# A change to a kernel

A Trainium2 kernel in Tile. Each change is traced through the code before it is run; then its result is given, and at the end why.

## The inputs

From the reference program:

~~~python
D_MODEL = 1024
BATCH = 1
SEQ = 512
DEPTH = 2
GRID_W = 64
CTX_LEN = 256
CHUNK = 128
A_GROUPS = 4
A_W = D_MODEL // 2
A_GROUP_DIM = A_W // A_GROUPS
B_HEAD_DIM = 64
B_W = D_MODEL // 2
B_HEADS = B_W // B_HEAD_DIM
WIN_H = 8
WIN_W = 16
MIX_IN = 2 * A_W + 3 * B_W
MIX_OUT = A_W + B_W
CONV_K = 31
CONV_W = D_MODEL
FFN = 4 * D_MODEL
N_EVEN = (DEPTH + 1) // 2
N_ODD = DEPTH // 2
EPS = 1e-6
NEG = -1e30
kernel_name = "hybrid_gmlp_natten_conformer_dit"
_drawn_inputs = setup_inputs
def setup_inputs(seed: int = 0) -> dict:
    key = jax.random.key(seed)
    ks = jax.random.split(key, 24)
    f32 = jnp.float32
    nrm = lambda k, shape, s: jax.random.normal(k, shape, f32) * s
    D = D_MODEL
    return {
        "x": nrm(ks[0], (BATCH, SEQ, D), 1.0),
        "c": nrm(ks[1], (BATCH, D), 1.0),
        "ctx": nrm(ks[2], (BATCH, CTX_LEN, D), 1.0),
        "c_ctx": nrm(ks[3], (D,), 1.0),
        "w_mod": nrm(ks[4], (DEPTH, D, 6 * D), 0.5 * D ** -0.5),
        "b_mod": nrm(ks[5], (DEPTH, 6 * D), 0.02),
        "norm_g": 1.0 + nrm(ks[6], (DEPTH, 2, D), 0.05),
        "w_in": nrm(ks[7], (N_EVEN, D, MIX_IN), D ** -0.5),
        "w_out": nrm(ks[8], (N_EVEN, MIX_OUT, D), MIX_OUT ** -0.5),
        "ln_v_g": 1.0 + nrm(ks[9], (N_EVEN, A_W), 0.05),
        "w_sp": nrm(ks[10], (N_EVEN, A_GROUPS, CHUNK, CHUNK), CHUNK ** -0.5),
        "b_sp": 1.0 + nrm(ks[11], (N_EVEN, A_GROUPS, CHUNK), 0.1),
        "rpb": nrm(ks[12], (N_EVEN, B_HEADS, 2 * WIN_H - 1, 2 * WIN_W - 1), 0.1),
        "w_pw1": nrm(ks[13], (N_ODD, D, 2 * CONV_W), D ** -0.5),
        "b_pw1": nrm(ks[14], (N_ODD, 2 * CONV_W), 0.02),
        "w_dw": nrm(ks[15], (N_ODD, CONV_K, CONV_W), CONV_K ** -0.5),
        "b_dw": nrm(ks[16], (N_ODD, CONV_W), 0.02),
        "ln_c_g": 1.0 + nrm(ks[17], (N_ODD, CONV_W), 0.05),
        "ln_c_b": nrm(ks[18], (N_ODD, CONV_W), 0.02),
        "w_pw2": nrm(ks[19], (N_ODD, CONV_W, D), CONV_W ** -0.5),
        "b_pw2": nrm(ks[20], (N_ODD, D), 0.02),
        "w_ff1": nrm(ks[21], (DEPTH, D, FFN), D ** -0.5),
        "w_ff2": nrm(ks[22], (DEPTH, FFN, D), FFN ** -0.5),
        "final_g": 1.0 + nrm(ks[23], (D,), 0.05),
    }
def setup_inputs(seed=0):
    import zlib
    import numpy as np
    out = dict(_drawn_inputs(seed))
    spreads = {}
    factors = {'ctx': 129.424,
     'ln_v_g': 7.194,
     'b_sp': 3.472,
     'rpb': 52.464,
     'b_pw1': 8.0,
     'b_dw': 8.0,
     'ln_c_g': 6.062,
     'ln_c_b': 28.23,
     'b_pw2': 8.0,
     'c_ctx': 8.0}
    for name, (base, spread) in spreads.items():
        noise = np.random.default_rng([zlib.crc32(name.encode()), seed]).standard_normal(out[name].shape)
        drawn = base * np.exp(spread * noise) if base else spread * noise
        out[name] = __import__('jax').numpy.asarray(drawn.astype(out[name].dtype))
    for name, factor in factors.items():
        out[name] = (out[name] * factor).astype(out[name].dtype)
    return out
~~~

## The kernel

This version passes the check below. Lines that stand in the diff are not repeated here, as marked.

~~~python
# ... lines 1 to 3 stand in the diff
import concourse.tile as tile
from concourse import mybir
from concourse._compat import with_exitstack
F32 = mybir.dt.float32
F32R = mybir.dt.float32r
AF = mybir.ActivationFunctionType
ALU = mybir.AluOpType
AX = mybir.AxisListType
P = 128
D = 1024
KC = D // P
T = 512
TC = 256
H = T // 2
EPS = 1e-6
NEG = -1e30
# ... lines 20 to 25 stand in the diff
V_LNV = V_FG + 8
V_BPW1 = V_LNV + 4
V_WDW = V_BPW1 + 16
V_BDW = V_WDW + 8 * CONV_K
V_LCG = V_BDW + 8
V_LCB = V_LCG + 8
V_BPW2 = V_LCB + 8
# ... lines 33 to 42 stand in the diff
@with_exitstack
def body(ctx: ExitStack, tc: tile.TileContext, I: dict, out: bass.AP):
    nc = tc.nc
    act, dve, pool, pe = nc.scalar, nc.vector, nc.gpsimd, nc.tensor
    cp = ctx.enter_context(tc.tile_pool(name="consts", bufs=1))
    wp = ctx.enter_context(tc.tile_pool(name="weights", bufs=1))
    bp = ctx.enter_context(tc.tile_pool(name="blocks", bufs=1))
    pp = ctx.enter_context(tc.tile_pool(name="psum", bufs=8, space=bass.MemoryType.PSUM))
    uid = [0]
    def nm(s):
        uid[0] += 1
        return f"{s}_{uid[0]}"
    def bank():
        return pp.tile([P, 512], F32, tag="ps", name=nm("ps"))
    def blk(dt=F32, s="b"):
        return bp.tile([P, 512], dt, tag="blk", name=nm(s), bufs=24)
    def slot(dt=F32, cols=512, s="b"):
        return bp.tile([P, cols], dt, tag="tmp", name=nm(s), bufs=6)
    def small(cols=8, s="sm"):
        return bp.tile([P, cols], F32, tag="small", name=nm(s), bufs=24)
    ma = ExitStack()
    mpa = ma.enter_context(tc.tile_pool(name="mixer_a", bufs=1))
    def aslot(dt=F32, s="a"):
# ... lines 66 to 71 stand in the diff
    for k in range(KC):
        if k < 2:
            w = wp.tile([P, 2048], F32, tag="raw", name=nm("raw"), bufs=2)
        else:
# ... lines 76 to 190 stand in the diff
            act.activation(sq, src, AF.Square)
            dve.tensor_tensor(self.acc[:, t0:t1], self.acc[:, t0:t1], sq, op=ALU.add)
        def rstd(self, t0, t1):
            ps = bank()[:, : t1 - t0]
            pe.matmul(ps, ones, self.acc[:, t0:t1], start=True, stop=True)
            sd = slot(cols=t1 - t0, s="sd")
            act.activation(sd, ps, AF.Sqrt, bias=epsc, scale=1.0 / D)
            r = slot(cols=t1 - t0, s="rstd")
            dve.reciprocal(r, sd)
            return r
    def gain(norm, s):
        t = small(8, "gs")
        dve.scalar_tensor_tensor(t, s, 1.0, vcol(V_NG, norm * 8, 8), op0=ALU.add, op1=ALU.mult)
        return t
    def modulated(src, k, r, gs, sh, hi, lo, t0, t1):
        t = slot(cols=t1 - t0, s="t")
        dve.scalar_tensor_tensor(t, src, gs[:, k : k + 1], r, op0=ALU.mult, op1=ALU.mult)
        act.activation(hi, t, AF.Identity, bias=sh[:, k : k + 1])
# ... lines 209 to 230 stand in the diff
        nc.sync.dma_start(t.rearrange("p (a b) -> p a b", b=TC), I["ctxT"][:, k : k + 2, :])
        ctile += [t[:, :TC], t[:, TC:]]
# ... lines 233 to 239 stand in the diff
    for k in range(KC):
        t = blk(F32R, "hc")
        hc.append((t[:, :TC], t[:, TC:]))
        modulated(ctile[k], k, rc, cgs, csh, hc[k][0], hc[k][1], 0, TC)
    def perm(t):
        return t.rearrange("p (b r c) -> p r b c", b=8, r=8)
    def tok(t):
        return t.rearrange("p (r b c) -> p r b c", b=8, r=8)
    q_s, k_s, kc_s, v_s = {}, {}, {}, {}
    def evac_qk(m, ps, t0, t1):
        kind, p_ = m
        if kind == "q":
            for e in range(2):
                t = aslot(s="qt")
                act.activation(perm(t), tok(ps), AF.Copy, scale=kon[:, C_HEAD + e : C_HEAD + e + 1])
                pr = (aslot(F32R, "qh"), aslot(F32R, "ql"))
                split(pr[0], pr[1], t, dve.tensor_copy)
                q_s[2 * p_ + e] = pr
        else:
            t = aslot(s="kt")
            act.copy(perm(t), tok(ps))
            pr = (mslot(F32R, "kh"), mslot(F32R, "kl"))
            split(pr[0], pr[1], t, dve.tensor_copy)
            k_s[p_] = pr
    def ctx_k(p_, w, c):
        ps = bank()[:, :TC]
        for k in range(KC):
            mm3(ps, (w[0][:, k, c : c + P], w[1][:, k, c : c + P]), hc[k], k == 0, k == KC - 1)
        t = mslot(F32R, "kc")
        act.copy(t[:, :TC], ps)
        dve.tensor_tensor(t[:, TC:], ps, t[:, :TC].bitcast(F32), op=ALU.subtract)
        kc_s[p_] = (t[:, :TC], t[:, TC:])
    def evac_v(m, ps, t0, t1):
        t = aslot(s="vt")
        act.copy(perm(t), tok(ps))
        v = mp.tile([P, 7, P], F32, tag="vtok", name=nm("vtok"), bufs=2)
        pa, pb = bank(), bank()
        for i in range(4):
            pe.transpose(pa[:, i * P : (i + 1) * P], t[:, i * P : (i + 1) * P], ident)
        for i in range(3):
            pe.transpose(pb[:, i * P : (i + 1) * P], t[:, i * P + 64 : (i + 1) * P + 64], ident)
        act.copy(v[:, 0:4, :].rearrange("p a b -> p (a b)"), pa)
        act.copy(v[:, 4:7, :].rearrange("p a b -> p (a b)"), pb[:, : 3 * P])
        v_s[m] = v
    vc = [mp.tile([P, 512], F32, tag="vc", name=f"vc{i}", bufs=2) for i in range(2)]
    def ctx_v(i, w):
        for n in range(2):
            ps = bank()[:, :256]
            for k in range(KC):
                hh, hl = hc[k][0][:, n * P : (n + 1) * P], hc[k][1][:, n * P : (n + 1) * P]
                pe.matmul(ps, hh, w[0][:, k, :], start=k == 0, stop=False)
# ... lines 291 to 296 stand in the diff
        for b in range(2):
            nc.sync.dma_start(
                rev[64 * b : 64 * b + 64, :265],
# ... lines 300 to 306 stand in the diff
                dve.tensor_tensor(
                    bt[:, kind, 128 * b : 128 * b + 128].rearrange("p (b r c) -> p b r c", r=8, c=8),
                    ps[:, o : o + 248].rearrange("p (r w) -> p r w", w=31)[:, :, :16].rearrange(
                        "p r (b c) -> p b r c", c=8),
# ... lines 311 to 322 stand in the diff
        sm, pts = {}, {}
        def scores(u):
            j, e = units[u]
            b0 = KSTART[j] // 8
            hd = 2 * p_ + e
            ps = bank()
            qh = tuple(q_s[hd][i][:, j * P : (j + 1) * P] for i in range(2))
            kk = tuple(k_s[p_][i][:, b0 * 64 : b0 * 64 + 256] for i in range(2))
            mm3(ps[:, :256], qh, kk, True, True)
# ... lines 332 to 341 stand in the diff
            dg = mp.tile([P, P], F32, tag="dg", name=nm("dg"), bufs=3)
            dve.tensor_scalar(dg, ident, st[:, 2:3], None, op0=ALU.mult)
            sm[u] = s, dg
        def turn(u):
            s, dg = sm.pop(u)
            pt = bank()
            for i in range(4):
                pe.matmul(pt[:, i * P : (i + 1) * P], s[:, i * P : (i + 1) * P], dg, start=True, stop=True)
            pts[u] = mp.tile([P, 512], F32, tag="pt", name=nm("pt"), bufs=3)
            (dve.tensor_copy if u % 2 else act.copy)(pts[u], pt)
        def weigh(u):
            j, e = units[u]
            b0 = KSTART[j] // 8
            hd = 2 * p_ + e
            ptt = pts.pop(u)
            i0 = b0 // 2 if b0 % 2 == 0 else 4 + b0 // 2
            lv = [v[:, i0 + i, e * 64 : e * 64 + 64] for i in range(2)]
            lv += [vc[n][:, hd * 64 : hd * 64 + 64] for n in range(2)]
            for i in range(4):
                pe.matmul(po[e * 64 : e * 64 + 64, j * P : (j + 1) * P], lv[i],
                          ptt[:, i * P : (i + 1) * P], start=i == 0, stop=i == 3)
# ... lines 363 to 368 stand in the diff
                weigh(u - 4)
            while fillers and done < (u + 1) * nf // 12:
                fillers.pop(0)()
                done += 1
# ... lines 373 to 383 stand in the diff
    for i in range(2):
        w = wtile(w_in[8 + i])
        gemm([(2 * i, w, 0), (2 * i + 1, w, P)], h, evac_v)
        ctx_v(i, w)
        fill(2)
    for p_ in (2, 3):
        def project(e, p_=p_):
            if e == 0:
                wqk[p_] = wtile(w_in[4 + p_])
            w = wqk[p_]
            if e < 2:
                gemm([(("q", "k")[e : e + 1] + (p_,), w, e * P)], h, evac_qk)
            else:
# ... lines 397 to 408 stand in the diff
            fill(1)
        w = wg[i]
        ps = bank()[:, :256]
        for k in range(KC):
            hh, hl = h[k][0][:, n * P : (n + 1) * P], h[k][1][:, n * P : (n + 1) * P]
# ... lines 414 to 441 stand in the diff
        if m % 2 == 0:
# ... lines 443 to 448 stand in the diff
        for n in range(4):
            pe.matmul(ps[:, n * P : (n + 1) * P], gn[n][:, g * P : (g + 1) * P], wsp[:, g, :],
                      start=True, stop=True)
        s = blk(s="sgate")
# ... lines 453 to 459 stand in the diff
        y[4 + p_] = pair(s="y")
        split(y[4 + p_][0], y[4 + p_][1], yb[p_])
    for g in range(4):
        y[g] = pair(s="y")
        split(y[g][0], y[g][1], ya[g])
    mix.close()
    ma.close()
    xp = ctx.enter_context(tc.tile_pool(name="stream", bufs=1))
    x = xp.tile([P, KC, T], F32, name="x")
    xs = [x[:, k, :] for k in range(KC)]
    nc.sync.dma_start(x, I["xT"])
    def residual(gate, ss):
        def evac(m, ps, t0, t1):
            dve.scalar_tensor_tensor(x[:, m, t0:t1], ps, gate[:, m : m + 1], x[:, m, t0:t1],
                                     op0=ALU.mult, op1=ALU.add)
# ... lines 475 to 482 stand in the diff
    ss = SumSq()
    finish_gemm([I["w_out"][i] for i in range(4)], y, residual(mods[(0, 2)], ss),
                ks=[4, 5, 6, 7, 0, 1, 2, 3])
    def mlp(l, h, filln):
        nonlocal ss
        ss = SumSq()
        gate = mods[(l, 5)]
        ff = ExitStack()
        fp = ff.enter_context(tc.tile_pool(name=f"hidden{l}", bufs=1))
        hid = {}
        def evac1(m, ps, t0, t1):
            g, i = m
            if (g, i) not in hid:
                hid[(g, i)] = tuple(fp.tile([P, T], F32R, tag="hid", name=nm("hid"), bufs=32) for _ in range(2))
            hi, lo = hid[(g, i)][0][:, t0:t1], hid[(g, i)][1][:, t0:t1]
            z = slot(cols=t1 - t0, s="z")
            act.activation(z, ps, AF.Relu)
            z2 = slot(cols=t1 - t0, s="z2")
            dve.tensor_tensor(z2, z, z, op=ALU.mult)
            split(hi, lo, z2)
        def ff1(g):
            i0 = 0
            if g == 0:
                w0, w1 = wtile(I["w_ff1"][l, 0]), wtile(I["w_ff1"][l, 1])
                gemm([((0, 0), w0, 0), ((0, 1), w0, P), ((0, 2), w1, 0), ((0, 3), w1, P)],
                     h, evac1, HALVES, together=True)
                i0 = 2
            for i in range(i0, 4):
                w = wtile(I["w_ff1"][l, 4 * g + i])
                gemm([((g, 2 * i), w, 0), ((g, 2 * i + 1), w, P)], h, evac1)
                fill(filln)
        def ff2(g):
            acts = [hid[(g, k)] for k in range(KC)]
            ev = residual(gate, ss if g == 3 else None)
            for i in range(4):
                w = wtile(I["w_ff2"][l, g, i])
                gemm([(2 * i, w, 0), (2 * i + 1, w, P)], acts, ev,
                     HALVES if g == 3 and i == 3 else FULL)
                fill(filln)
        for g in range(4):
            ff1(g)
            if g:
                ff2(g - 1)
        ff2(3)
        ff.close()
    h = make_h(ss, 1, 0, 3, 4, xs)
    mlp(0, h, 1)
    h = make_h(ss, 2, 1, 0, 1, xs)
    TP = T + 2 * PAD + 1
    conv = ExitStack()
# ... lines 533 to 603 stand in the diff
    bg = small(8, "bg")
    dve.tensor_tensor(bg, vcol(V_BPW2, 0, 8), g1, op=ALU.mult)
    def evac_pw2(m, ps, t0, t1):
        t = slot(cols=t1 - t0, s="pw2")
# ... lines 608 to 622 stand in the diff
    def cols(v):
        return v.reshape(-1, P).T
    def wt(w):
        k, n = w.shape
        return w.reshape(k // P, P, n // 256, 256).transpose(2, 1, 0, 3).reshape(n // 256, P, (k // P) * 256)
    a = {}
    a["xT"] = g["x"][0].reshape(T, KC, P).transpose(2, 1, 0)
    a["ctxT"] = g["ctx"][0].reshape(TC, KC, P).transpose(2, 1, 0)
    cc = np.zeros((P, KC, 32), f)
    cc[:, :, 0] = cols(g["c"][0])
    cc[:, :, 1] = cols(g["c_ctx"])
    a["cc"] = cc
    a["cB"] = np.broadcast_to(g["c"], (P, D))
    wm = g["w_mod"]
    a["wmA"] = wm[0][:, :2048].reshape(KC, P, 2048)
    rest = np.concatenate([wm[0][:, 2048:].T, wm[1].T], 0)
    a["wmB"] = rest.reshape(40, 2, P, D).transpose(0, 2, 1, 3).reshape(40, P, 2 * D)
    vec = [cols(g["b_mod"]), cols(g["norm_g"]), cols(g["final_g"]), cols(g["ln_v_g"]), cols(g["b_pw1"]),
           g["w_dw"][0].reshape(CONV_K, KC, P).transpose(2, 1, 0).reshape(P, KC * CONV_K),
           cols(g["b_dw"]), cols(g["ln_c_g"]), cols(g["ln_c_b"]), cols(g["b_pw2"])]
    a["vec"] = np.concatenate(vec, 1)
    kon = np.zeros((P, NC_), f)
    kon[:, C_ID : C_ID + P] = np.eye(P)
    kon[:, C_ANTI : C_ANTI + P] = np.eye(P)[::-1]
    c = (np.arange(P) // 64) * 8 + np.arange(P) % 8
    for kind, sh in enumerate((0, -8, -16)):
        key = np.arange(256)
        wrel = sh + (key // 64) * 8 + key % 8
        lo = c - 8
        if kind == 0:
            lo = np.maximum(lo, 0)
        if kind == 2:
            lo = np.minimum(lo, 0)
        ok = (wrel[None, :] >= lo[:, None]) & (wrel[None, :] < lo[:, None] + 16)
        kon[:, C_MASK + kind * 256 : C_MASK + (kind + 1) * 256] = np.where(ok, 0.0, NEG)
    kon[:64, C_HEAD] = 0.125
    kon[64:, C_HEAD + 1] = 0.125
    kon[:, C_TAP : C_TAP + 32] = np.tile(np.eye(32), (4, 1))
    a["kon"] = kon
    wd = np.pad(g["w_dw"][0], ((0, 1), (0, 0))).reshape(8, 4, KC, 4, 32)
    a["w_taps"] = wd.transpose(1, 4, 2, 3, 0).reshape(P, KC, 32)
    w = g["w_in"][0]
    qk = [np.concatenate([w[:, 1024 + i * P : 1024 + (i + 1) * P], w[:, 1536 + i * P : 1536 + (i + 1) * P]], 1)
          for i in range(4)]
    a["w_in"] = wt(np.concatenate([w[:, :1024]] + qk + [w[:, 2048:]], 1))
    a["w_out"] = wt(g["w_out"][0])
    w = g["w_pw1"][0]
    a["w_pw1"] = wt(w.reshape(D, 2, KC, P).transpose(0, 2, 1, 3).reshape(D, 2 * D))
    a["w_pw2"] = wt(g["w_pw2"][0])
    a["w_ff1"] = np.stack([wt(g["w_ff1"][l]) for l in range(2)])
    a["w_ff2"] = np.stack([np.stack([wt(g["w_ff2"][l][D * i : D * (i + 1)]) for i in range(4)]) for l in range(2)])
    a["w_spT"] = g["w_sp"][0].transpose(2, 0, 1)
    a["b_sp"] = g["b_sp"][0]
    a["rpb"] = np.pad(g["rpb"][0].reshape(-1), 16)
    return {k: np.ascontiguousarray(v) for k, v in a.items()}
def kernel(**inputs):
    import concourse.bacc as _bacc
    from concourse.bass_utils import run_bass_kernel_spmd as _run
    nc = _bacc.Bacc("TRN2", target_bir_lowering=False, num_devices=1)
    arrays, args = {}, {}
    for name, a in _layout(inputs).items():
        arrays[f"in_{name}_dram"] = a
        args[name] = nc.dram_tensor(f"in_{name}_dram", a.shape, mybir.dt.from_np(a.dtype), kind="ExternalInput").ap()
    out = nc.dram_tensor("out_0_dram", (P, KC, T), F32, kind="ExternalOutput").ap()
    with tile.TileContext(nc) as tc:
        body(tc, args, out)
    r = _run(nc, [arrays], core_ids=[0])
    got = r.results[0]["out_0_dram"]
    return np.ascontiguousarray(got.reshape(P, KC, T).transpose(2, 1, 0).reshape(1, T, D))
~~~

## The check

Each version is built for the chip and then run in the instruction-level simulator with its race detector on. The run must end, and the outputs must be finite and agree with the reference within bounds. A version can fail by a data race, a semaphore race, a deadlock, NaN or inf, wrong values, a read of memory that it has not written, or a refusal by the build. The simulator fills memory that was never written with NaN and refuses most reads of bytes that still belong to an earlier tile. Tile gives a tile its slot at its first write; tiles of one tag take their slots in the order in which the code first writes them, while other ready work may be reordered; a deadlock over slots is found when the kernel is built.

## Change 1, to the kernel above

~~~diff
--- before.py
+++ after.py
@@ -1,3 +1,4 @@
+import math
 from contextlib import ExitStack
 import numpy as np
 import concourse.bass as bass
@@ -20,6 +21,7 @@
 CONV_K = 31
 PAD = CONV_K // 2
 WPRIO = 600
+NDVE = 4
 V_BMOD = 0
 V_NG = V_BMOD + 96
 V_FG = V_NG + 32
@@ -33,10 +35,10 @@
 NV = V_BPW2 + 8
 C_ID = 0
 C_ANTI = C_ID + P
-C_MASK = C_ANTI + P
-C_HEAD = C_MASK + 3 * 256
+C_HEAD = C_ANTI + P
 C_TAP = C_HEAD + 2
-NC_ = C_TAP + 32
+C_MASK = C_TAP + 32
+NC_ = C_MASK + 3 * 256
 KSTART = [0, 8, 24, 32]
 KKIND = [0, 1, 1, 2]
 SHIFT = [0, -8, -8, -16]
@@ -66,6 +68,11 @@
         return mpa.tile([P, 512], dt, tag="ablk", name=nm(s), bufs=12)
     cc = cp.tile([P, KC, 32], F32, name="cc")
     nc.sync.dma_start(cc, I["cc"])
+    x0 = []
+    for k in range(KC):
+        t = aslot(s="x0")
+        x0.append(t)
+        nc.sync.dma_start(t, I["xT"][:, k, :])
     st = ExitStack()
     sp = st.enter_context(tc.tile_pool(name="start", bufs=1))
     wmA = []
@@ -76,115 +83,37 @@
             w = sp.tile([P, 2048], F32, name=f"wmA{k}")
         nc.sync.dma_start(w, I["wmA"][k])
         wmA.append(w)
-    x0 = []
-    for k in range(KC):
-        t = aslot(s="x0")
-        x0.append(t)
-        nc.sync.dma_start(t, I["xT"][:, k, :])
     vec = cp.tile([P, NV], F32, name="vec")
     nc.sync.dma_start(vec, I["vec"])
     kon = cp.tile([P, NC_], F32, name="kon")
-    nc.sync.dma_start(kon, I["kon"])
+    nc.sync.dma_start(kon[:, :C_MASK], I["kon"][:, :C_MASK])
     ident = kon[:, C_ID : C_ID + P]
     anti = kon[:, C_ANTI : C_ANTI + P]
     ones = cp.tile([P, P], F32, name="ones")
     dve.memset(ones, 1.0)
     epsc = cp.tile([P, 1], F32, name="epsc")
     dve.memset(epsc, EPS)
+    eps4 = cp.tile([P, 1], F32, name="eps4")
+    dve.memset(eps4, 4 * EPS)
     def vcol(base, i, n=1):
         return vec[:, base + i : base + i + n]
     def raw_tile(src):
         t = wp.tile([P, 2048], F32, tag="raw", name=nm("raw"), bufs=2)
         nc.sync.dma_start(t, src)
         return t
-    sc = cp.tile([P, KC, 32], F32, name="sc")
-    act.activation(sc, cc, AF.Silu)
-    mods = {}
-    pm = bank()
-    for k in range(KC):
-        w = wmA[k]
-        for g in range(4):
-            pe.matmul(pm[32 * g : 32 * g + 32, :], sc[:, k, :], w[:, g * 512 : (g + 1) * 512],
-                      start=k == 0, stop=k == KC - 1)
-    st.close()
-    ms = slot(s="ms")
-    act.copy(ms, pm)
-    pmt = bank()
-    for j in range(4):
-        pe.transpose(pmt[:, j * P : (j + 1) * P], ms[:, j * P : (j + 1) * P], ident)
-    modA = cp.tile([P, 2, 16], F32, name="modA")
-    for v in range(2):
-        dve.tensor_tensor(
-            modA[:, v, :].rearrange("p (g j) -> p g j", j=4),
-            pmt.rearrange("p (j g m) -> p m g j", g=4, m=32)[:, v],
-            vcol(V_BMOD, 0, 16).rearrange("p (g j) -> p g j", j=4),
-            op=ALU.add,
-        )
-    mods[(0, 0)], mods[(0, 1)] = modA[:, 0, 0:8], modA[:, 0, 8:16]
-    csh, cs = modA[:, 1, 0:8], modA[:, 1, 8:16]
-    cB = cp.tile([P, D], F32, name="cB")
-    nc.sync.dma_start(cB, I["cB"])
-    act.activation(cB, cB, AF.Silu)
-    gemv_queue = []
-    def add_gemv(l, q):
-        t = cp.tile([P, 8], F32, name=f"mod{l}{q}")
-        mods[(l, q)] = t
-        for i in range(4):
-            def go(i=i, t=t, l=l, q=q):
-                n0 = l * 48 + q * 8 + 2 * i
-                w = raw_tile(I["wmB"][(n0 - 16) // 2])
-                for e in range(2):
-                    wv = w[:, e * D : (e + 1) * D]
-                    dve.tensor_tensor_reduce(
-                        out=wv, in0=wv, in1=cB, scale=1.0, scalar=vcol(V_BMOD, n0 + e),
-                        op0=ALU.mult, op1=ALU.add, accum_out=t[:, 2 * i + e : 2 * i + e + 1])
-            gemv_queue.append(go)
-    for l, q in [(0, 2), (0, 3), (0, 4), (0, 5)] + [(1, q) for q in range(6)]:
-        add_gemv(l, q)
-    def fill(n=1):
-        for _ in range(n):
-            if gemv_queue:
-                gemv_queue.pop(0)()
-    def wtile(src):
-        with tc.high_priority(offset=WPRIO):
-            return wtile_(src)
-    def wtile_(src):
-        w = raw_tile(src)
-        hi = wp.tile([P, KC, 256], F32R, tag="whi", name=nm("whi"), bufs=2)
-        lo = wp.tile([P, KC, 256], F32R, tag="wlo", name=nm("wlo"), bufs=2)
-        wv = w.rearrange("p (k c) -> p k c", c=256)
-        act.copy(hi, wv)
-        dve.tensor_tensor(lo, wv, hi.bitcast(F32), op=ALU.subtract)
-        return hi, lo
-    def split(hi, lo, src, e=None):
-        (e or act.copy)(hi, src)
-        dve.tensor_tensor(lo, src, hi.bitcast(F32), op=ALU.subtract)
-    def mm3(ps, w, a, first, last):
-        pe.matmul(ps, w[0], a[0], start=first, stop=False)
-        pe.matmul(ps, w[1], a[0], start=False, stop=False)
-        pe.matmul(ps, w[0], a[1], start=False, stop=last)
     FULL = [(0, T)]
     HALVES = [(0, H), (H, T)]
-    def gemm(ws, acts, evac, ranges=FULL, ks=range(KC), together=False):
-        ks = list(ks)
-        for t0, t1 in ranges:
-            for grp in ([ws] if together else [[w] for w in ws]):
-                pss = [bank() for _ in grp]
-                for k in ks:
-                    for (m, w, c), ps in zip(grp, pss):
-                        mm3(ps[:, : t1 - t0],
-                            (w[0][:, k, c : c + P], w[1][:, k, c : c + P]),
-                            (acts[k][0][:, t0:t1], acts[k][1][:, t0:t1]),
-                            k == ks[0], k == ks[-1])
-                for (m, w, c), ps in zip(grp, pss):
-                    evac(m, ps[:, : t1 - t0], t0, t1)
+    mods = {}
     class SumSq:
         def __init__(self):
             self.acc = None
         def add(self, src, t0, t1):
             if self.acc is None:
                 self.acc = slot(s="acc")
-                assert t0 == 0
+                self.done = 0
+            if self.done < t1:
+                assert self.done == t0
+                self.done = t1
                 act.activation(self.acc[:, t0:t1], src, AF.Square)
                 return
             sq = slot(cols=t1 - t0, s="sq")
@@ -209,22 +138,107 @@
         dve.scalar_tensor_tensor(lo, t, sh[:, k : k + 1], hi.bitcast(F32), op0=ALU.add, op1=ALU.subtract)
     def pair(s="h"):
         return blk(F32R, s + "hi"), blk(F32R, s + "lo")
-    def make_h(ss, norm, l, qs, qc, xs):
+    def make_h(ss, norm, l, qs, qc, xs, rs=None):
         hs = [pair() for _ in range(KC)]
         gs = gain(norm, mods[(l, qc)])
-        for t0, t1 in HALVES:
-            r = ss.rstd(t0, t1)
+        for i, (t0, t1) in enumerate(HALVES):
+            r = rs[i] if rs else ss.rstd(t0, t1)
             for k in range(KC):
                 modulated(xs[k][:, t0:t1], k, r, gs, mods[(l, qs)],
                           hs[k][0][:, t0:t1], hs[k][1][:, t0:t1], t0, t1)
         return hs
+    sc = cp.tile([P, KC, 32], F32, name="sc")
+    act.activation(sc, cc, AF.Silu)
+    ss = SumSq()
+    for k in range(KC):
+        ss.add(x0[k], 0, T)
+    r0 = [ss.rstd(t0, t1) for t0, t1 in HALVES]
+    pm = bank()
+    for k in range(KC):
+        w = wmA[k]
+        for g in range(4):
+            pe.matmul(pm[32 * g : 32 * g + 32, :], sc[:, k, :], w[:, g * 512 : (g + 1) * 512],
+                      start=k == 0, stop=k == KC - 1)
+    st.close()
+    ms = slot(s="ms")
+    act.copy(ms, pm)
+    pmt = bank()
+    for j in range(4):
+        pe.transpose(pmt[:, j * P : (j + 1) * P], ms[:, j * P : (j + 1) * P], ident)
+    modA = cp.tile([P, 2, 16], F32, name="modA")
+    for v in range(2):
+        dve.tensor_tensor(
+            modA[:, v, :].rearrange("p (g j) -> p g j", j=4),
+            pmt.rearrange("p (j g m) -> p m g j", g=4, m=32)[:, v],
+            vcol(V_BMOD, 0, 16).rearrange("p (g j) -> p g j", j=4),
+            op=ALU.add,
+        )
+    mods[(0, 0)], mods[(0, 1)] = modA[:, 0, 0:8], modA[:, 0, 8:16]
+    csh, cs = modA[:, 1, 0:8], modA[:, 1, 8:16]
+    cB = cp.tile([P, D], F32, name="cB")
+    gemv_queue = []
+    def add_gemv(l, q):
+        t = cp.tile([P, 8], F32, name=f"mod{l}{q}")
+        mods[(l, q)] = t
+        for i in range(4):
+            def go(i=i, t=t, l=l, q=q):
+                n0 = l * 48 + q * 8 + 2 * i
+                w = raw_tile(I["wmB"][(n0 - 16) // 2])
+                for e in range(2):
+                    wv = w[:, e * D : (e + 1) * D]
+                    dve.tensor_tensor_reduce(
+                        out=wv, in0=wv, in1=cB, scale=1.0, scalar=vcol(V_BMOD, n0 + e),
+                        op0=ALU.mult, op1=ALU.add, accum_out=t[:, 2 * i + e : 2 * i + e + 1])
+            gemv_queue.append(go)
+    for l, q in [(0, 2), (0, 3), (0, 4), (0, 5)] + [(1, q) for q in range(6)]:
+        add_gemv(l, q)
+    def fill(n=1):
+        for _ in range(n):
+            if gemv_queue:
+                gemv_queue.pop(0)()
+    def wtile(src, first=False):
+        if first:
+            return wtile_(src)
+        with tc.high_priority(offset=WPRIO):
+            return wtile_(src)
+    def wtile_(src):
+        w = raw_tile(src)
+        hi = wp.tile([P, KC, 256], F32R, tag="whi", name=nm("whi"), bufs=2)
+        lo = wp.tile([P, KC, 256], F32R, tag="wlo", name=nm("wlo"), bufs=2)
+        wv = w.rearrange("p (k c) -> p k c", c=256)
+        act.copy(hi, wv)
+        dve.tensor_tensor(lo, wv, hi.bitcast(F32), op=ALU.subtract)
+        return hi, lo
+    def split(hi, lo, src, e=None):
+        (e or act.copy)(hi, src)
+        dve.tensor_tensor(lo, src, hi.bitcast(F32), op=ALU.subtract)
+    def mm3(ps, w, a, first, last):
+        pe.matmul(ps, w[0], a[0], start=first, stop=False)
+        pe.matmul(ps, w[1], a[0], start=False, stop=False)
+        pe.matmul(ps, w[0], a[1], start=False, stop=last)
+    def gemm(ws, acts, evac, ranges=FULL, ks=range(KC), together=False):
+        ks = list(ks)
+        for t0, t1 in ranges:
+            for grp in ([ws] if together else [[w] for w in ws]):
+                pss = [bank() for _ in grp]
+                for k in ks:
+                    for (m, w, c), ps in zip(grp, pss):
+                        mm3(ps[:, : t1 - t0],
+                            (w[0][:, k, c : c + P], w[1][:, k, c : c + P]),
+                            (acts[k][0][:, t0:t1], acts[k][1][:, t0:t1]),
+                            k == ks[0], k == ks[-1])
+                for (m, w, c), ps in zip(grp, pss):
+                    evac(m, ps[:, : t1 - t0], t0, t1)
     mix = ExitStack()
     mp = mix.enter_context(tc.tile_pool(name="mixer", bufs=1))
     def mslot(dt=F32, s="m"):
         return mp.tile([P, 512], dt, tag="mblk", name=nm(s), bufs=11)
-    ss = SumSq()
-    for k in range(KC):
-        ss.add(x0[k], 0, T)
+    w_in = I["w_in"]
+    wqk = {}
+    wqk[0], wqk[1] = wtile(w_in[4], True), wtile(w_in[5], True)
+    nc.sync.dma_start(kon[:, C_MASK:], I["kon"][:, C_MASK:])
+    nc.sync.dma_start(cB, I["cB"])
+    act.activation(cB, cB, AF.Silu)
     ctile = []
     for k in range(0, KC, 2):
         t = aslot(s="ctx")
@@ -233,7 +247,7 @@
     sc_ss = SumSq()
     for k in range(KC):
         sc_ss.add(ctile[k], 0, TC)
-    h = make_h(ss, 0, 0, 0, 1, x0)
+    h = make_h(ss, 0, 0, 0, 1, x0, r0)
     hc = []
     cgs = gain(0, cs)
     rc = sc_ss.rstd(0, TC)
@@ -291,6 +305,8 @@
                 pe.matmul(ps, hl, w[0][:, k, :], start=False, stop=False)
                 pe.matmul(ps, hh, w[1][:, k, :], start=False, stop=k == KC - 1)
             dve.tensor_copy(vc[n][:, i * 256 : (i + 1) * 256], ps)
+    biases = mp.tile([P, 13, 256], F32, name="biases")
+    pool.memset(biases[:, 12, :], 0.0)
     def head_bias(hd):
         rev = mp.tile([P, 272], F32, tag="rev", name=nm("rev"), bufs=2)
         src = I["rpb"]
@@ -300,7 +316,7 @@
                 bass.AP(src.tensor, src.offset + hd * 465 + 8 * b, [[31, 8], [1, 8], [1, 265]]))
         ps = bank()
         pe.matmul(ps[:, :265], anti, rev[:, :265], start=True, stop=True)
-        bt = mp.tile([P, 4, 256], F32, tag="bias", name=nm("bias"), bufs=2)
+        bt = biases[:, 3 * (hd % 4) : 3 * (hd % 4) + 3, :]
         for kind, sh in enumerate((0, -8, -16)):
             for b in range(2):
                 o = 16 + sh + 16 * b
@@ -311,12 +327,18 @@
                     kon[:, C_MASK + kind * 256 + 128 * b : C_MASK + kind * 256 + 128 * b + 128].rearrange(
                         "p (b r c) -> p b r c", r=8, c=8),
                     op=ALU.add)
-        pool.memset(bt[:, 3, :], 0.0)
-        return bt
     yb = {}
+    def gelu2(dst, ps, n):
+        t = slot(cols=n, s="gelu")
+        act.activation(t, ps, AF.Square, scale=math.sqrt(0.044715))
+        dve.scalar_tensor_tensor(t, t, 1.0, ps, op0=ALU.add, op1=ALU.mult)
+        act.activation(t, t, AF.Tanh, scale=math.sqrt(2.0 / math.pi))
+        dve.scalar_tensor_tensor(dst, t, 1.0, ps, op0=ALU.add, op1=ALU.mult)
     def attention(p_, fillers=()):
         fillers, nf, done = list(fillers), len(fillers), 0
-        bts = [head_bias(2 * p_ + e) for e in range(2)]
+        if p_ == 0:
+            head_bias(0)
+            head_bias(1)
         po = bank()
         v = v_s[p_]
         units = [(j, e) for j in range(4) for e in range(2)]
@@ -332,10 +354,10 @@
             mm3(ps[:, 256:], qh, kc_s[p_], True, True)
             s = mp.tile([P, 512], F32, tag="s", name=nm("s"), bufs=3)
             st = small(4, "st")
-            kind = KKIND[j]
+            kind = 3 * (hd % 4) + KKIND[j]
             dve.tensor_tensor_reduce(
                 out=s.rearrange("p (a b) -> p a b", b=256), in0=ps.rearrange("p (a b) -> p a b", b=256),
-                in1=bts[e][:, kind : 4 : 3 - kind, :], scale=-1.0, scalar=3e38,
+                in1=biases[:, kind : 13 : 12 - kind, :], scale=-1.0, scalar=3e38,
                 op0=ALU.add, op1=ALU.min, accum_out=st[:, 0:1])
             act.activation(s, s, AF.Exp, bias=st[:, 0:1], scale=-1.0, accum_out=st[:, 1:2])
             dve.reciprocal(st[:, 2:3], st[:, 1:2])
@@ -363,6 +385,8 @@
         for u in range(8 + 4):
             if u < 8:
                 scores(u)
+            if u in (2, 3) and p_ < 3:
+                head_bias(2 * p_ + u)
             if 0 <= u - 2 < 8:
                 turn(u - 2)
             if 0 <= u - 4 < 8:
@@ -373,11 +397,8 @@
         b = mslot(s="yb")
         act.copy(tok(b), perm(po))
         yb[p_] = b
-    w_in = I["w_in"]
-    wqk = {}
-    wqk[0], wqk[1] = wtile(w_in[4]), wtile(w_in[5])
     lst = [(("q", 0), wqk[0], 0), (("k", 0), wqk[0], P), (("q", 1), wqk[1], 0), (("k", 1), wqk[1], P)]
-    gemm(lst, h, evac_qk, HALVES and FULL, together=True)
+    gemm(lst, h, evac_qk, together=True)
     ctx_k(0, wqk[0], P)
     ctx_k(1, wqk[1], P)
     fill(2)
@@ -397,12 +418,13 @@
                 ctx_k(p_, w, P)
                 fill(2)
         attention(p_ - 2, [lambda e=e: project(e) for e in range(3)])
-    bsp = mp.tile([P, 4, P], F32, tag="bsp", name="bsp", bufs=1)
+    bsp = blk(s="bsp").rearrange("p (g q) -> p g q", q=P)
     nc.sync.dma_start(bsp, I["b_sp"].partition_broadcast(P))
-    wsp = mp.tile([P, 4, P], F32, tag="wsp", name="wsp", bufs=1)
+    wsp = blk(s="wsp").rearrange("p (g q) -> p g q", q=P)
     nc.sync.dma_start(wsp, I["w_spT"])
     gn = [blk(s="gn") for _ in range(4)]
     wg = {}
+    gmv = mp.tile([P, 4, 4, 2], F32, name="gmv")
     def gate_part(i, n):
         if n == 0:
             wg[i] = wtile(w_in[2 + i])
@@ -414,28 +436,28 @@
             pe.matmul(ps, hh, w[0][:, k, :], start=k == 0, stop=False)
             pe.matmul(ps, hl, w[0][:, k, :], start=False, stop=False)
             pe.matmul(ps, hh, w[1][:, k, :], start=False, stop=k == KC - 1)
-        gt = slot(cols=256, s="gt")
-        act.activation(gt, ps, AF.Gelu_apprx_tanh)
-        mv = small(4, "mv")
+        gt = gn[n][:, i * 256 : (i + 1) * 256]
+        gelu2(gt, ps, 256)
         for e in range(2):
             bs = small(6, "bs")
             dve.bn_stats(bs, gt[:, e * P : (e + 1) * P])
-            dve.bn_aggr(mv[:, 2 * e : 2 * e + 2], bs)
-        sd = small(2, "gsd")
-        act.activation(sd, mv[:, 1:4:2], AF.Sqrt, bias=epsc)
-        rs = small(2, "grs")
+            dve.bn_aggr(gmv[:, n, 2 * i + e, :], bs)
+    def gate_norm():
+        sd = mp.tile([P, 16], F32, name="gsd")
+        act.activation(sd, gmv[:, :, :, 1].rearrange("p a b -> p (a b)"), AF.Sqrt, bias=eps4)
+        rs = mp.tile([P, 16], F32, name="grs")
         dve.reciprocal(rs, sd)
-        for e in range(2):
-            g = 2 * i + e
-            dve.tensor_scalar(gn[n][:, g * P : (g + 1) * P], gt[:, e * P : (e + 1) * P],
-                              mv[:, 2 * e : 2 * e + 1], rs[:, e : e + 1],
-                              op0=ALU.subtract, op1=ALU.mult)
+        for n in range(4):
+            for g in range(4):
+                dve.tensor_scalar(gn[n][:, g * P : (g + 1) * P], gn[n][:, g * P : (g + 1) * P],
+                                  gmv[:, n, g, 0:1], rs[:, 4 * n + g : 4 * n + g + 1],
+                                  op0=ALU.subtract, op1=ALU.mult)
     attention(2, [lambda i=i, n=n: gate_part(i, n) for i in range(2) for n in range(4)])
     ya = {}
     u_s = {}
     def evac_u(m, ps, t0, t1):
         u = blk(s="u")
-        act.activation(u, ps, AF.Gelu_apprx_tanh)
+        gelu2(u, ps, T)
         u_s[m] = u
     wu = {}
     def u_part(m):
@@ -443,6 +465,7 @@
             wu[m // 2] = wtile(w_in[m // 2])
             fill(1)
         gemm([(m, wu[m // 2], (m % 2) * P)], h, evac_u)
+    gate_norm()
     attention(3, [lambda m=m: u_part(m) for m in range(4)])
     for g in range(4):
         ps = bank()
@@ -453,7 +476,7 @@
         dve.scalar_tensor_tensor(
             s.rearrange("p (n q) -> p n q", q=P), ps.rearrange("p (n q) -> p n q", q=P),
             vcol(V_LNV, g), bsp[:, g : g + 1, :].to_broadcast([P, 4, P]), op0=ALU.mult, op1=ALU.add)
-        dve.tensor_tensor(s, s, u_s[g], op=ALU.mult)
+        dve.scalar_tensor_tensor(s, s, 0.5, u_s[g], op0=ALU.mult, op1=ALU.mult)
         ya[g] = s
     y = {}
     for p_ in range(4):
@@ -475,8 +498,13 @@
             if ss is not None:
                 ss.add(x[:, m, t0:t1], t0, t1)
         return evac
-    def finish_gemm(srcs, acts, evac, ks=range(KC), filln=2):
-        for i, s in enumerate(srcs):
+    def finish_gemm(srcs, acts, evac, ks=range(KC), filln=2, start=False):
+        i0 = 0
+        if start:
+            w0, w1 = wtile(srcs[0]), wtile(srcs[1])
+            gemm([(0, w0, 0), (1, w0, P), (2, w1, 0), (3, w1, P)], acts, evac, HALVES, ks, together=True)
+            i0 = 2
+        for i, s in list(enumerate(srcs))[i0:]:
             w = wtile(s)
             gemm([(2 * i, w, 0), (2 * i + 1, w, P)], acts, evac, HALVES if i == 3 else FULL, ks)
             fill(filln)
@@ -533,71 +561,103 @@
     vp = conv.enter_context(tc.tile_pool(name="conv", bufs=1))
     wq = vp.tile([P, KC, 32], F32, name="wq")
     nc.sync.dma_start(wq, I["w_taps"])
-    zs = []
-    for c in range(KC):
+    zs, wds, y4s = [], {}, {}
+    lsum, lsq = vp.tile([P, T], F32, name="lsum"), vp.tile([P, T], F32, name="lsq")
+    m0 = vp.tile([P, T], F32, name="m0")
+    def glu(c):
         w = wtile(I["w_pw1"][c])
-        yt = vp.tile([P, TP], F32, tag="ypad", name=nm("ypad"), bufs=3)
+        yt = vp.tile([P, TP], F32, tag="ypad", name=nm("ypad"), bufs=6)
         pool.memset(yt[:, :PAD], 0.0)
         pool.memset(yt[:, PAD + T :], 0.0)
         got = {}
-        def evac_pw(m, ps, t0, t1):
-            if m == "g":
-                sg = slot(s="sg")
-                act.activation(sg, ps, AF.Sigmoid, bias=vcol(V_BPW1, 8 + c))
-                got["g"] = sg
-            else:
-                got["a"] = ps
-        gemm([("g", w, P), ("a", w, 0)], h, evac_pw, together=c < 1)
-        dve.scalar_tensor_tensor(yt[:, PAD : PAD + T], got["a"], vcol(V_BPW1, c), got["g"],
-                                 op0=ALU.add, op1=ALU.mult)
+        def evac(m, ps, t0, t1):
+            got[m] = ps
+        gemm([("g", w, P), ("a", w, 0)], h, evac, together=c < 1)
+        with tc.high_priority(offset=WPRIO):
+            sg = slot(s="sg")
+            act.activation(sg, got["g"], AF.Sigmoid, bias=vcol(V_BPW1, 8 + c))
+            dve.scalar_tensor_tensor(yt[:, PAD : PAD + T], got["a"], vcol(V_BPW1, c), sg,
+                                     op0=ALU.add, op1=ALU.mult)
+            if c >= NDVE:
+                for g in range(4):
+                    y4 = vp.tile([P, T + 28], F32, tag="y4", name=nm("y4"), bufs=8)
+                    for u in range(4):
+                        nc.sync.dma_start(y4[32 * u : 32 * u + 32], yt[32 * g : 32 * g + 32, u : u + T + 28])
+                    y4s[c, g] = y4
+        return yt
+    def taps_dve(c, yt):
         z = vp.tile([P, T], F32, name=nm("zc"), tag="zc", bufs=8)
-        if c < 4:
-            dve.tensor_scalar(z, yt[:, 0:T], vcol(V_WDW, c * CONV_K), vcol(V_BDW, c),
-                              op0=ALU.mult, op1=ALU.add)
-            for k in range(1, CONV_K):
-                dve.scalar_tensor_tensor(z, yt[:, k : k + T], vcol(V_WDW, c * CONV_K + k), z,
-                                         op0=ALU.mult, op1=ALU.add)
-        else:
-            wd = vp.tile([P, 32, 32], F32, tag="wd", name=nm("wd"), bufs=2)
-            pool.tensor_tensor(
-                wd, kon[:, C_TAP : C_TAP + 32].unsqueeze(1).to_broadcast([P, 32, 32]),
-                wq[:, c].unsqueeze(2).to_broadcast([P, 32, 32]), op=ALU.mult)
-            ps = bank()
-            y4s = []
-            for g in range(4):
-                y4 = vp.tile([P, T + 28], F32, tag="y4", name=nm("y4"), bufs=8)
-                for u in range(4):
-                    nc.sync.dma_start(y4[32 * u : 32 * u + 32], yt[32 * g : 32 * g + 32, u : u + T + 28])
-                y4s.append(y4)
+        dve.tensor_scalar(z, yt[:, 0:T], vcol(V_WDW, c * CONV_K), vcol(V_BDW, c),
+                          op0=ALU.mult, op1=ALU.add)
+        for k in range(1, CONV_K):
+            dve.scalar_tensor_tensor(z, yt[:, k : k + T], vcol(V_WDW, c * CONV_K + k), z,
+                                     op0=ALU.mult, op1=ALU.add)
+        return z
+    def taps_pe(c):
+        z = vp.tile([P, T], F32, name=nm("zc"), tag="zc", bufs=8)
+        wd = vp.tile([P, 32, 32], F32, tag="wd", name=nm("wd"), bufs=2)
+        pool.tensor_tensor(
+            wd, kon[:, C_TAP : C_TAP + 32].unsqueeze(1).to_broadcast([P, 32, 32]),
+            wq[:, c].unsqueeze(2).to_broadcast([P, 32, 32]), op=ALU.mult)
+        for t0, t1 in (HALVES if c == KC - 1 else FULL):
+            ps = bank()[:, : t1 - t0]
             for k in range(8):
                 for g in range(4):
-                    pe.matmul(ps[32 * g : 32 * g + 32, :], wd[:, g * 8 + k, :], y4s[g][:, 4 * k : 4 * k + T],
-                              start=k == 0, stop=k == 7)
-            act.activation(z, ps, AF.Identity, bias=vcol(V_BDW, c))
-        zs.append(z)
-        fill(1)
-    fill(100)
-    def colsum(parts_):
-        ps = bank()
-        for i, t in enumerate(parts_):
-            pe.matmul(ps, ones, t, start=i == 0, stop=i == len(parts_) - 1)
-        return ps
-    sa = slot(s="sum")
-    dve.tensor_tensor(sa, zs[0], zs[1], op=ALU.add)
-    for k in range(2, KC):
-        dve.tensor_tensor(sa, sa, zs[k], op=ALU.add)
-    mean = slot(s="mean")
-    act.activation(mean, colsum([sa]), AF.Copy, scale=1.0 / D)
-    lss = SumSq()
-    for k in range(KC):
-        dve.tensor_tensor(zs[k], zs[k], mean, op=ALU.subtract)
-        lss.add(zs[k], 0, T)
-    r = lss.rstd(0, T)
+                    pe.matmul(ps[32 * g : 32 * g + 32, :], wd[:, g * 8 + k, :],
+                              y4s[c, g][:, 4 * k + t0 : 4 * k + t1], start=k == 0, stop=k == 7)
+            act.activation(z[:, t0:t1], ps, AF.Identity, bias=vcol(V_BDW, c))
+        return z
+    def colsum(ps, t):
+        pe.matmul(ps, ones, t, start=True, stop=True)
+    def take(c, e, ranges=FULL):
+        z = zs[c]
+        for t0, t1 in ranges:
+            e.tensor_tensor(z[:, t0:t1], z[:, t0:t1], m0[:, t0:t1], op=ALU.subtract)
+            if c == 0:
+                e.tensor_copy(lsum[:, t0:t1], z[:, t0:t1])
+                act.activation(lsq[:, t0:t1], z[:, t0:t1], AF.Square)
+            else:
+                e.tensor_tensor(lsum[:, t0:t1], lsum[:, t0:t1], z[:, t0:t1], op=ALU.add)
+                sq = slot(cols=t1 - t0, s="sq")
+                act.activation(sq, z[:, t0:t1], AF.Square)
+                e.tensor_tensor(lsq[:, t0:t1], lsq[:, t0:t1], sq, op=ALU.add)
+    zs = {}
+    for c in range(KC):
+        yt = glu(c)
+        if c < NDVE:
+            zs[c] = taps_dve(c, yt)
+        if c == 3:
+            pool.tensor_tensor(m0, zs[0], zs[1], op=ALU.add)
+            ps = bank()
+            colsum(ps, m0)
+            act.activation(m0, ps, AF.Copy, scale=1.0 / 256.0)
+        if c >= 3:
+            take(c - 3, pool)
+        if c - 2 >= NDVE:
+            zs[c - 2] = taps_pe(c - 2)
+    for c in range(KC - 2, KC):
+        zs[c] = taps_pe(c)
+    for c in range(KC - 3, KC):
+        take(c, dve, HALVES if c == KC - 1 else FULL)
     ch = [pair(s="ch") for _ in range(KC)]
-    for k in range(KC):
-        dve.tensor_tensor(zs[k], zs[k], r, op=ALU.mult)
-        act.activation(zs[k], zs[k], AF.Silu, scale=vcol(V_LCG, k), bias=vcol(V_LCB, k))
-        split(ch[k][0], ch[k][1], zs[k])
+    for t0, t1 in HALVES:
+        n = t1 - t0
+        p1, p2 = bank()[:, :n], bank()[:, :n]
+        colsum(p1, lsum[:, t0:t1])
+        colsum(p2, lsq[:, t0:t1])
+        mu, m2 = slot(cols=n, s="mu"), slot(cols=n, s="m2")
+        act.activation(mu, p1, AF.Copy, scale=1.0 / D)
+        act.activation(m2, mu, AF.Square)
+        dve.scalar_tensor_tensor(m2, p2, 1.0 / D, m2, op0=ALU.mult, op1=ALU.subtract)
+        act.activation(m2, m2, AF.Sqrt, bias=epsc)
+        r = slot(cols=n, s="r")
+        dve.reciprocal(r, m2)
+        for k in range(KC):
+            z = zs[k][:, t0:t1]
+            (pool if k % 2 else dve).tensor_tensor(z, z, mu, op=ALU.subtract)
+            dve.tensor_tensor(z, z, r, op=ALU.mult)
+            act.activation(z, z, AF.Silu, scale=vcol(V_LCG, k), bias=vcol(V_LCB, k))
+            split(ch[k][0][:, t0:t1], ch[k][1][:, t0:t1], z)
     conv.close()
     ss = SumSq()
     g1 = mods[(1, 2)]
@@ -608,15 +668,16 @@
         act.activation(t, ps, AF.Identity, scale=g1[:, m : m + 1], bias=bg[:, m : m + 1])
         dve.tensor_tensor(x[:, m, t0:t1], x[:, m, t0:t1], t, op=ALU.add)
         ss.add(x[:, m, t0:t1], t0, t1)
-    finish_gemm([I["w_pw2"][i] for i in range(4)], ch, evac_pw2)
+    finish_gemm([I["w_pw2"][i] for i in range(4)], ch, evac_pw2, start=True)
     h = make_h(ss, 3, 1, 3, 4, xs)
     mlp(1, h, 0)
     for t0, t1 in HALVES:
         r = ss.rstd(t0, t1)
+        o = wp.tile([P, KC, H], F32, tag="raw", name=nm("o"), bufs=2)
         for k in range(KC):
-            o = slot(cols=t1 - t0, s="o")
-            dve.scalar_tensor_tensor(o, x[:, k, t0:t1], vcol(V_FG, k), r, op0=ALU.mult, op1=ALU.mult)
-            nc.sync.dma_start(out[:, k, t0:t1], o)
+            dve.scalar_tensor_tensor(o[:, k, :], x[:, k, t0:t1], vcol(V_FG, k), r, op0=ALU.mult, op1=ALU.mult)
+            if k % 4 == 3:
+                nc.sync.dma_start(out[:, k - 3 : k + 1, t0:t1], o[:, k - 3 : k + 1, :])
 def _layout(inp):
     g = {k: np.asarray(v) for k, v in inp.items()}
     f = np.float32
~~~

### Trace

1. Hunks in order.
 - `math` import; `NDVE = 4`; `C_MASK` moves to the end of `kon`, whose DMA is split at `C_MASK`.
 - `x0` loads move ahead of `wmA`; `eps4` is added.
 - `SumSq` gains `done`; `make_h` takes `rs`; the statistics `r0` move ahead of the modulation matmuls; helpers move.
 - The first two `wtile` calls lose priority; `cB` loads later.
 - One `biases` [P,13,256] replaces tag `bias`; `head_bias` of the next pair is issued inside `attention`.
 - `gelu2` replaces the Gelu table; `gmv` and `gate_norm` are new; `bsp` and `wsp` move to tag `blk`; `u` takes a 0.5.
 - `finish_gemm(start=True)` for w_pw2.
 - Conv: `ypad` 3 to 6 slots, `lsum`, `lsq`, `m0`, GpSimd work, deferred `taps_pe`, one-pass variance.
 - The output goes through `o` in tag `raw`.

2. `kon` columns: ID 0, ANTI 128, HEAD 256, TAP 258, MASK 290, end 1058. `_layout` uses the same names. The first DMA covers 0:290, the second 290:1058; the second stands before the first `head_bias`. Every byte read has a writer.

3. Early `tmp` slots (6): `acc` and `sq` for x0, `sd` and `r0[0]`, `sd` and `r0[1]`, then `ms`, the context `acc`, its `sq`, and `t`. While `make_h` runs, the held ones are `r0[0]`, `r0[1]` and the context `acc`, leaving three. `ablk` holds 8 x0 + 4 ctx = 12 of 12, and later users follow the releases.

4. Does the strided bias slice name the right rows? `kind = 3 * (hd % 4) + KKIND[j]`, slice `kind : 13 : 12 - kind`. Kind 0 gives 0, 12. Kind 7 has step 5: 7, 12. Kind 11 has step 1: 11, 12. Always two rows, and row 12 is the memset zero row. Pair 0 reads rows 0..5 and fills heads 2, 3 (rows 6..11); pair 1 fills heads 4, 5 (rows 0..5) after pair 0's scores in code order, a WAR on one tile that Tile tracks. Heads 6, 7 come in pair 2; `p_ < 3` stops there.

5. `gelu2`: t = 0.044715x², then (t+1)x, tanh of √(2/π) times it, then (t+1)x = 2·gelu. Each DVE instruction has one PSUM input. The gate's normalisation of 2g has variance 4σ² and uses `eps4`, so it is unchanged; `u` is doubled and multiplied by 0.5. `gmv[:, n, 2 * i + e]` fills 16 pairs before `gate_norm`; `rs` index 4n+g matches the flattening.

6. Slots of `blk` (24): h 16, then bsp, wsp and gn 4 take the eight from hc after its last reader `ctx_k(3)`: 22. `u0`, `u1` make 24. Does `u2` deadlock, with h held? h is freed when the m=3 matmuls finish. Those need a PSUM bank and `wu[1]`, not `u2`. While `u2` waits, its bank, its `t` and `po` are held, so banks and `tmp` slots remain. The m=3 matmuls can be issued ahead of the blocked DVE write, h releases 16, and `u2` proceeds. There is no cycle. Afterwards y (16) + ya (4) = 20.

7. Mixer-phase SBUF in bytes. consts: cc 1024, vec 436·4 → 1760, kon 4256, ones 512, eps pair 64, sc 1024, modA 128, cB 4096, mods 320 = 13184. weights 49152. blocks 49152+12288+768 = 62208. mixer_a 24576. mixer: 22528+7168+4096+13312+2176+6144+1536+6144+256 = 63360. Total 212480 against about 208 KiB (about 212,800), so it fits by only a few hundred bytes, on printed tiles. Conv: 13184+49152+62208+16384 + (1024+13056+16384+8192+17280+6144 = 62080) = 203008.

8. `fill(100)` is gone. Are all 40 queue entries issued? Before w_out: 2, then 4, 4, 2 and 2 = 14. w_out adds 8: 22, where (0,3), (0,4), (0,5) need 16. `mlp(0)` offers 14+16 = 30, so all 40 finish before the conv; `mods[(1, q)]` are written before use.

9. `SumSq` in w_pw2 with `start`: half 0, m=0 writes 0:256, done=256; m=1..3 add. Half 1, m=0: 256<512 and done equals t0, Square writes 256:512, done=512. m=4, 5 FULL add; m=6, 7 add by halves. No unwritten read.

10. Conv, first trips: c=0..3 use `taps_dve`. At c=3, `m0` = z0+z1, column sum over 256 channels, scale 1/256, then `take(0)`. At c=6 `take(3)` and `taps_pe(4)`; at c=7 `take(4)`, written one trip earlier, and `taps_pe(5)`. Then taps 6, 7 and takes 5, 6, 7. Each z is taken once after being written. All GpSimd operands are SBUF tiles; the Trainium skill rules out its PSUM access, and none occurs.

11. `y4` has 8 slots; c=4 and c=5 fill them, and `glu(6)` writes four more before `taps_pe(4)` in code. Does this block for ever? Releasing `y4(4, g)` needs the taps matmuls, which need `wd`, a bank, and data already loaded. Banks of gemm(6) are freed by `sg` and the GLU multiply into `yt(6)`, before the y4 DMAs; `yt(6)` takes slot 0, freed by `taps_dve(0)`. Nothing in `taps_pe(4)` depends on `y4(6)`, and other ready work may pass a blocked first write. The same holds for c=7 with `taps_pe(5)`. The wait graph is acyclic. w_pw1 weights 7 need `raw`, `whi`, `wlo` only, independent of y4.

12. `taps_pe` bounds: 4·7+512 = 540 columns, the y4 width; u=3 reads yt up to 543 = TP. The halves for c=7 write z in two parts. Four column groups have `start` per quadrant, which the Trainium skill's PSUM page calls independent.

13. LayerNorm: sums of z−m0 and their squares give mu and E[z²]−mu²; subtracting mu restores the centred value. The shift m0 keeps cancellation small in fp32. `tmp` per half: mu, m2, r, with m2 freed at the reciprocal; two halves fit. `o` is 8·256 = 2048 columns in `raw`, and its DMAs cover k 0..3 and 4..7 in both halves.

14. Weighing: no certain fault was found. The riskiest new access is the write of `y4` for c=6 ahead of `taps_pe(4)`; it closes because those matmuls read only `y4s[c, g]` of c=4 and `wd`. Next are the 26 wanted `blk` tiles, closed by h's release after m=3, and the space margin of a few hundred bytes. The forecast is a pass, with slot deadlock the leading alternative.

Verdict before the run: it passes the check (chance of passing: 77 in 100).

### Result

The version passed the check.

## Why change 1 passed

A near version read memory that it had not written, or went out of bounds:

~~~text
RuntimeError: Attempt to read data for sbuf tensor acc_1087_6625 (id: 889) accessed memory that's potentially conflicting with
  - sg_1029_6194 (line 62, id: 843)
~~~

From that version to this one:

~~~diff
--- before.py
+++ after.py
@@ -111,5 +111,8 @@
             if self.acc is None:
                 self.acc = slot(s="acc")
-                assert t0 == 0
+                self.done = 0
+            if self.done < t1:
+                assert self.done == t0
+                self.done = t1
                 act.activation(self.acc[:, t0:t1], src, AF.Square)
                 return
~~~

The place most open to breaking is the running sum of squares in the second half of w_pw2. `finish_gemm(..., ch, evac_pw2, start=True)` runs four column blocks under `HALVES` with `together=True`. The calls therefore reach `ss.add` as m=0..3 on 0:256, then m=0..3 on 256:512, and only then m=4 on 0:512.

The near version allocates `acc` and writes it by Square only when `self.acc is None`, which covers columns 0:256. The call for m=0 on 256:512 then goes to `dve.tensor_tensor(self.acc[:, t0:t1], self.acc[:, t0:t1], sq, op=ALU.add)` and reads columns that nobody wrote.

The message fits. The buffer read is an `acc` tile, and the conflicting one is `sg`, which comes from `slot(s="sg")` and shares tag `tmp` with `slot(s="acc")`. The message names the tiles but not the columns, so the half is derived from the code.

In this version `if self.done < t1:` is true at 256 < 512. `assert self.done == t0` holds, and Square writes the second half first. The deciding rule, that bytes still belonging to an earlier tile may not be read, comes from the stated check and the message.

The trace in hindsight. The forecast was right, and step 9 decided it: it runs both halves and finds the Square write of 256:512 before any add there.

Step 7 is false in one term. It counts "17280" for `y4`, but 540·4 = 2160 bytes pads to 2176, times 8 = 17408. The conv pool is then 62208 and the total 203136 bytes, still below about 208 KiB.

Step 14 ranks the `y4` write as "the riskiest new access", while the near run failed at the access of step 9.

The build and run settle the doubts over the 26 `blk` tiles, the eight `y4` slots and the space margin of a few hundred bytes. Steps 6 and 11 relied on ready work passing a blocked first write. The chip was not run.

To carry over. When a GEMM's loop order changes from whole rows to halves across several column blocks, check that an accumulator initialised on its first call has every column range written before the first add to that range.
